# A change to a kernel

A Trainium2 kernel in raw Bass. Each change is traced through the code before it is run; then its result is given, and at the end why.

## The inputs

From the reference program:

~~~python
D_MODEL = 1024
BATCH = 1
SEQ = 256
DEPTH = 2
HEAD_DIM = 64
ROPE_THETA = 10000.0
EPS = 1e-6
SWA_WIDTH = D_MODEL // 2
SWA_Q_HEADS = SWA_WIDTH // HEAD_DIM
SWA_KV_HEADS = SWA_Q_HEADS // 4
SWA_GROUP = SWA_Q_HEADS // SWA_KV_HEADS
WINDOW = 128
BLOCK = 128
DIFF_V_DIM = 2 * HEAD_DIM
DIFF_WIDTH = D_MODEL - SWA_WIDTH
DIFF_HEADS = DIFF_WIDTH // DIFF_V_DIM
MIX_WIDTH = SWA_WIDTH + DIFF_WIDTH
COL_QA = SWA_Q_HEADS * HEAD_DIM
COL_KA = SWA_KV_HEADS * HEAD_DIM
COL_VA = SWA_KV_HEADS * HEAD_DIM
COL_QD = DIFF_HEADS * 2 * HEAD_DIM
COL_KD = DIFF_HEADS * 2 * HEAD_DIM
COL_VD = DIFF_HEADS * DIFF_V_DIM
IN_COLS = COL_QA + COL_KA + COL_VA + COL_QD + COL_KD + COL_VD
SPLITS = [COL_QA, COL_QA + COL_KA, COL_QA + COL_KA + COL_VA,
          COL_QA + COL_KA + COL_VA + COL_QD,
          COL_QA + COL_KA + COL_VA + COL_QD + COL_KD]
D_FF = 3584
N_EXPERTS = 8
TOP_K = 2
MOE_ROWS = 256
N_DENSE = (DEPTH + 1) // 2
N_MOE = DEPTH // 2
N_MOD = 6
def setup_inputs(seed: int = 0) -> dict:
    key = jax.random.key(seed)
    ks = jax.random.split(key, 24)
    f32 = jnp.float32
    nrm = lambda k, shape, s: jax.random.normal(k, shape, f32) * s
    D, F, E = D_MODEL, D_FF, N_EXPERTS
    return {
        "x": nrm(ks[0], (BATCH, SEQ, D), 1.0),
        "c": nrm(ks[1], (BATCH, D), 1.0),
        "positions": jnp.broadcast_to(jnp.arange(SEQ, dtype=jnp.int32)[None, :], (BATCH, SEQ)),
        "ada_w": nrm(ks[2], (DEPTH, D, N_MOD * D), D ** -0.5),
        "ada_b": nrm(ks[3], (DEPTH, N_MOD * D), 0.02),
        "norm_mix_g": 1.0 + nrm(ks[4], (DEPTH, D), 0.02),
        "norm_ffn_g": 1.0 + nrm(ks[5], (DEPTH, D), 0.02),
        "w_in": nrm(ks[6], (DEPTH, D, IN_COLS), D ** -0.5),
        "w_out": nrm(ks[7], (DEPTH, MIX_WIDTH, D), MIX_WIDTH ** -0.5),
        "sink": nrm(ks[8], (DEPTH, SWA_Q_HEADS), 0.5),
        "lam_q1": nrm(ks[9], (DEPTH, HEAD_DIM), 0.1),
        "lam_k1": nrm(ks[10], (DEPTH, HEAD_DIM), 0.1),
        "lam_q2": nrm(ks[11], (DEPTH, HEAD_DIM), 0.1),
        "lam_k2": nrm(ks[12], (DEPTH, HEAD_DIM), 0.1),
        "subln_g": 1.0 + nrm(ks[13], (DEPTH, DIFF_V_DIM), 0.02),
        "ffn_w_gate": nrm(ks[14], (N_DENSE, D, F), D ** -0.5),
        "ffn_w_up": nrm(ks[15], (N_DENSE, D, F), D ** -0.5),
        "ffn_w_down": nrm(ks[16], (N_DENSE, F, D), F ** -0.5),
        "router_w": nrm(ks[17], (N_MOE, D, E), D ** -0.5),
        "moe_w_gate": nrm(ks[18], (N_MOE, E, D, F), D ** -0.5),
        "moe_w_up": nrm(ks[19], (N_MOE, E, D, F), D ** -0.5),
        "moe_w_down": nrm(ks[20], (N_MOE, E, F, D), F ** -0.5),
        "final_g": 1.0 + nrm(ks[21], (D,), 0.02),
    }
def setup_inputs(seed=0):
    import zlib
    import numpy as np
    out = dict(_drawn_inputs(seed))
    spreads = {}
    factors = {'norm_mix_g': 2.72,
     'sink': 64.0,
     'lam_q1': 4.274,
     'lam_q2': 2.974,
     'subln_g': 3.343,
     'final_g': 7.581}
    for name, (base, spread) in spreads.items():
        noise = np.random.default_rng([zlib.crc32(name.encode()), seed]).standard_normal(out[name].shape)
        drawn = base * np.exp(spread * noise) if base else spread * noise
        out[name] = __import__('jax').numpy.asarray(drawn.astype(out[name].dtype))
    for name, factor in factors.items():
        out[name] = (out[name] * factor).astype(out[name].dtype)
    return out
~~~

## The kernel

This version passes the check below. Parts that the changes do not touch are left out, as marked.

~~~python
import collections
import math
from contextlib import ExitStack
import numpy as np
import concourse.bass as bass
from concourse import mybir
ALU = mybir.AluOpType
ACT = mybir.ActivationFunctionType
AX_X = mybir.AxisListType.X
F32 = mybir.dt.float32
F32R = mybir.dt.float32r
I32 = mybir.dt.int32
U32 = mybir.dt.uint32
P = 128
D = 1024
SEQ = 256
DEPTH = 2
NT = SEQ // P
KD = D // P
HEAD = 64
HALF = HEAD // 2
EPS = 1e-6
N_WIN = 8
N_DIFF = 4
# ... lines 25 to 29 left out
HB = BLOCK // 2
N_EXP = 8
MAX_OVER = 5
SCALE = HEAD ** -0.5
# ... lines 34 to 39 left out
IN_CHUNKS = 5
# ... lines 41 to 58 left out
OUT_BANK = {(0, 0): 2, (1, 0): 4, (0, 1): 3, (1, 1): 5}
VECS = 7 * KD
# ... lines 61 to 66 stand in the diff
WIDE = (1024, 1024, 1024, 512)
HU = 256
GU_CHUNKS = (4, 4, 4, 2)
DOWN_CHUNKS = (2, 2, 2, 1)
RAWS = 9
FIRST_USE = (0, 1, 3, 5, 2, 4, 6, 7, 8)
# ... lines 73 to 76 left out
GROUPS = ((0,), (1, 2), (3, 4), (5, 6), (7,))
OVER_PASSES = "AB"
PASS_ROWS = {"A": 64, "B": 64, "X": 32}
SLOT_CAP = [sum(PASS_ROWS[c] for c in passes) for passes in SLOT_PASSES]
# ... lines 81 to 85 left out
GROUP_CAP = [sum(SLOT_CAP[s] for s in group) for group in GROUPS]
GROUP_BASE = [SLOT_BASE[group[0]] for group in GROUPS]
MOST = max(GROUP_CAP)
GROUP_AT = [0, max(GROUP_CAP[0::2])]
ROWS_WIDE = GROUP_AT[1] + max(GROUP_CAP[1::2])
UNIT_BANKS = {"A": (0, 1), "B": (2, 3), "X": (4,)}
TURN_AT = {"A": 1, "B": 3, "X": 4}
STORES = {"A": 2, "B": 2, "X": 4}
DOWN_AT = ({"A": (5, 0)}, {"A": (5, 0), "B": (6, 0), "X": (7, 0)}, {"X": (7, HU)}, {"A": (5, 0), "X": (7, 0)},
           {"X": (7, HU)}, {"A": (5, 0), "B": (6, 0)}, {"A": (7, 0)}, {"A": (5, 0)})
SHARES_BANK = (2, 4)
# ... lines 97 to 103 stand in the diff
    return sum(PASS_ROWS[d] for d in passes[:passes.index(c)])
def step_before(s, n):
# ... lines 106 to 116 left out
def plan_chunks():
    queue, loads, before, plan = list(FIRST_USE), [0] * RAWS, [None] * RAWS, {}
# ... lines 119 to 125 left out
        before[b] = g
# ... lines 127 to 174 left out
        self.sem, self.n = sem, 0
# ... lines 176 to 210 left out
def build(nc, x_in, c_in, positions, inv_freq, ada_w, ada_b, mix_g, ffn_g, w_in, w_out, sink,
# ... lines 212 to 214 left out
    with ExitStack() as ctx:
# ... lines 216 to 220 left out
        def place(name, shape, dtype, at=None):
            words = int(np.prod(shape[1:]))
            size = words * 4
            return nc.alloc_sbuf_tensor_at(name, shape, dtype, offset=region(size) if at is None else at)
# ... lines 225 to 228 left out
        at = region(2 * CH * 4)
# ... lines 230 to 237 left out
        xn = place("xn", [P, NT, D], F32)
        at = region(2 * KD * SEQ * 4)
        hTh = place("hT_hi", [P, KD, SEQ], F32R, at)
        hTl = place("hT_lo", [P, KD, SEQ], F32R, at + KD * SEQ * 4)
        hX = place("hX", [P, KD, ROWS_WIDE], F32, at)
        ysb = place("ysb", [P, 3, 512], F32, at + KD * ROWS_WIDE * 4)
        at = region(3 * 512 * 4)
# ... lines 245 to 253 left out
        at = at_work = region(17 * 1024)
# ... lines 255 to 262 left out
        subg = place("subg", [P, DEPTH, P], F32, at + 15360)
# ... lines 264 to 266 left out
        arg = place("arg", [P, 2, NT, HALF], F32, at + 16896)
        sg = place("sg", [P, 2, HB], F32, at)
# ... lines 269 to 274 stand in the diff
        at_pick = at + 12 * HU * 4
        pick = place("pick", [P, NT, MOST], F32, at_pick)
# ... lines 277 to 279 left out
        ident = place("ident", [P, P], F32)
        iota_row = place("iota_row", [P, MOST], F32)
        ones = place("ones", [P, P], F32)
        before = place("before", [P, P], F32)
# ... lines 284 to 292 left out
        sinks = place("sinks", [P, DEPTH * N_WIN], F32)
        negsink = place("negsink", [P, DEPTH * N_WIN], F32)
        lams = place("lams", [P, 2, DEPTH], F32)
        lame = place("lame", [P, 2, DEPTH], F32)
# ... lines 297 to 303 stand in the diff
        A = place("A", [P, DEPTH, 2, KD], F32)
        half_neg = place("half_neg", [P, 8], F32)
        ssq = place("ssq", [P, NT], F32)
        ms = place("ms", [P, NT], F32)
        rstd = place("rstd", [P, NT], F32)
# ... lines 309 to 319 left out
        lg = place("lg", [P, NT, N_EXP], F32)
# ... lines 321 to 328 left out
        chosen = place("chosen", [P, NT, N_EXP], F32)
        wtmp = place("wtmp", [P, NT, N_EXP], F32)
        posS = place("posS", [P, NT, N_EXP], F32)
# ... lines 332 to 337 left out
        ssq_half = place("ssq_half", [P, NT, 2], F32)
# ... lines 339 to 353 left out
        first = over_gate("first", [P, N_EXP])
# ... lines 355 to 376 left out
        ps = ctx.enter_context(nc.psum_tensor("ps", [P, 8, 512], F32))
        def sem(name):
            return ctx.enter_context(nc.semaphore(name))
        w_loaded = [sem(f"w_loaded{i}") for i in range(RING + 2)]
        rows_loaded, x_loaded = sem("rows_loaded"), sem("x_loaded")
        consts_loaded, late_loaded, steps_loaded = sem("consts_loaded"), sem("late_loaded"), sem("steps_loaded")
        bias_loaded, table_ready = sem("bias_loaded"), sem("table_ready")
        setup_done, vec_silu, vec_ps, vec_cols = sem("setup_done"), sem("vec_silu"), sem("vec_ps"), sem("vec_cols")
        arg_ready, sin_done, lam_dot, lam_exp = sem("arg_ready"), sem("sin_done"), sem("lam_dot"), sem("lam_exp")
        hi_done, lo_done, parts_used = sem("hi_done"), sem("lo_done"), sem("parts_used")
        half_loaded, lead_mod, lead_turned, lead_ps = (
            sem("half_loaded"), sem("lead_mod"), sem("lead_turned"), sem("lead_ps"))
        ada_used, mod_ready, cols_ps, cols_ready = sem("ada_used"), sem("mod_ready"), sem("cols_ps"), sem("cols_ready")
        gate_mix, gate_ff = sem("gate_mix"), sem("gate_ff")
        sq_done, ms_done, rstd_done, xn_done = sem("sq_done"), sem("ms_done"), sem("rstd_done"), sem("xn_done")
        tr_ps, tr_copied, tr_hi, tr_lo = sem("tr_ps"), sem("tr_copied"), sem("tr_hi"), sem("tr_lo")
        proj_ps, rope_done = sem("proj_ps"), sem("rope_done")
        qkT_ps, qkT_even, qkT_odd = sem("qkT_ps"), sem("qkT_even"), sem("qkT_odd")
        s_ps, max_done, exp_done, probs_done = sem("s_ps"), sem("max_done"), sem("exp_done"), sem("probs_done")
        pt_ps, pt_done, o_ps, o_done = sem("pt_ps"), sem("pt_done"), sem("o_ps"), sem("o_done")
        dsq_done, dms_done, drstd_done, mix_done = sem("dsq_done"), sem("dms_done"), sem("drstd_done"), sem("mix_done")
        wo_ps, x_mixed = sem("wo_ps"), sem("x_mixed")
# ... lines 399 to 405 stand in the diff
        m_loaded = [sem(f"m_loaded{i}") for i in range(RAWS)]
        moe_done, dest_ready, rows_filled = sem("moe_done"), sem("dest_ready"), sem("rows_filled")
        y_last, y_got, y_early, half_sq = sem("y_last"), sem("y_got"), sem("y_early"), sem("half_sq")
        def signals(name, loaded):
            return Signals(loaded, *(sem(name + what) for what in Signals._fields[1:]))
        over_less, over_picked = sem("over_less"), sem("over_picked")
        main = signals("m_", m_loaded)
        over = signals("o_", [sem(f"o_loaded{i}") for i in range(OVER_RING)])
        pick_last, turned_pick, pick_copied, last_ps = (
            sem("pick_last"), sem("turned_pick"), sem("pick_copied"), sem("last_ps"))
# ... lines 416 to 449 left out
            return t[:].rearrange("p (k g n) -> p k g n", g=2, n=WIDE[n])
# ... lines 451 to 456 stand in the diff
        hg_ff = [t[:].rearrange("p c (k g n) -> p c k g n", k=4, g=2) for t in (Hg, Lg)]
# ... lines 458 to 461 left out
        def token_part(a, i):
            t, q = i // 2, i % 2
            return a[:, 4 * q:4 * q + 4, t * P:t * P + P]
# ... lines 465 to 648 left out
        def _(pool):
# ... lines 650 to 676 left out
            def spread_gate(layer, which):
                r, done = 1 + which, (gate_mix, gate_ff)[which]
# ... lines 679 to 710 left out
        def _(act):
            for t in range(NT):
                act.dma_start(x[:, t, :], x_in[0, t * P:t * P + P, :]).then_inc(x_loaded, 16)
# ... lines 714 to 717 left out
            def high(q, wslot, hslot, off, n, loaded, freed):
# ... lines 719 to 721 left out
                act.activation(halves(hslot)[0][:, off:off + n], W[:, wslot, off:off + n],
                               ACT.Copy).then_inc(hi_done, 1)
            def straight(kind, layer, c):
# ... lines 725 to 734 stand in the diff
                act.wait_ge(moe_done, i + 1)
                act.activation(xn[:, t, cols], x[:, t, cols], ACT.Square, scale=D ** -0.5,
                               accum_out=ssq_half[:, t, h:h + 1]).then_inc(half_sq, 1)
            def turned_high(n, i):
                if n % 3 == 1:
                    act.wait_ge(tr_ps, TURNS * n + i + 1)
                    src = turned_rows(n, i)
                else:
                    act.wait_ge(tr_copied, copied(n, i))
                    src = tmp_part(i)
                act.activation(token_part(hTh, i), src, ACT.Copy).then_inc(tr_hi, 1)
            def lead_turned_high(p):
                i = LEAD_UNITS[p]
                act.wait_ge(tr_copied, p + 1)
                act.activation(token_part(hTh, i), tmp_part(p), ACT.Copy).then_inc(tr_hi, 1)
# ... lines 750 to 757 left out
            def attention(layer):
# ... lines 759 to 762 left out
                for j in range(PAIRS + 2):
                    if j in (5, 9):
                        t = j // 4 - 1
                        act.wait_ge(o_done, PAIRS * layer + 4 * t + 2)
                        for h in range(N_DIFF):
                            at = WIN_WIDTH + h * P
                            act.activation(qk[:, t, h * P:h * P + P], xn[:, t, at:at + P], ACT.Square,
                                           accum_out=ssq_d[:, N_DIFF * t + h:N_DIFF * t + h + 1]).then_inc(dsq_done, 1)
# ... lines 771 to 854 left out
            def silu(sig, z, n):
# ... lines 856 to 862 left out
                i.then_inc(sig.silu, 1)
            def turned_units(sig, z, n):
                j = 4 if n < NPH - 1 else 2
                act.wait_ge(sig.turned, z.at(n))
# ... lines 867 to 869 left out
                for c in z.passes:
                    if c != "X":
                        i = act.activation(maT[:, c == "B", 0:j, :],
                                           ps[:, TURN_AT[c], 0:j * P].rearrange("p (j n) -> p j n", n=P), ACT.Copy)
                i.then_inc(sig.copied, 1)
            def modulated_rows(sig, count, at, n, banks):
                act.wait_ge(sig.gathered, count)
                for k in range(KD):
                    a = act.activation(hX[:, k, at:at + n], gathered_at(n, banks, k), ACT.Identity,
# ... lines 879 to 885 stand in the diff
                    r = pass_row(z.passes, c)
                    for h in range(STORES[c]):
                        n, w = PASS_ROWS[c], D // STORES[c]
                        src = ysbX[n * h:n * h + n, :] if c == "X" else ysb[n * h:n * h + n, z.down_at[c][0] - 5, :]
                        act.dma_start(to(r, n, slice(w * h, w * h + w)), src).then_inc(sig.stored, 16)
# ... lines 891 to 893 left out
            def step(s, n):
                z = MainSlot(s)
                if n == NPH - 1 and s == GROUPS[GROUP_OF[s]][-1]:
                    if s < LAST:
                        modulated_group(GROUP_OF[s] + 1, GATHER_BANKS[GROUP_OF[s]])
                    else:
                        act.wait_ge(turned_pick, 1)
                        act.activation(pickT[:], ps[:, 2, 0:NT * P].rearrange("p (t n) -> p t n", t=NT),
                                       ACT.Copy).then_inc(pick_copied, 1)
# ... lines 903 to 907 left out
            def overflow():
                any_over = act.value_load(table[0:1, 1, 0:1], min_val=0, max_val=1)
                with act.If(any_over > 0):
                    with act.Fori(0, MAX_OVER) as o:
                        used = act.value_load(table[0:1, 1, bass.ds(o, 1)], min_val=0, max_val=1)
                        with act.If(used > 0):
                            z = OverSlot(o)
                            modulated_rows(over, o + 1, z.rows_at, OVER_CAP, OVER_GATHER)
# ... lines 916 to 918 left out
                            store_rows(over, z, lambda r, n, cols: y_over[bass.ds(o, 1), r:r + n, cols].rearrange(
# ... lines 920 to 926 stand in the diff
                        overflow()
                    step(s, n)
            square(0, 0)
            square(0, 1)
# ... lines 931 to 950 left out
            act.dma_start(rw[:], router_w[0].rearrange("(k p) e -> p k e", p=P)).then_inc(late_loaded, 16)
            act.dma_start(fing[:], final_g.partition_broadcast(P)).then_inc(late_loaded, 16)
# ... lines 953 to 958 left out
            turned_high(1, 2)
            turned_high(1, 3)
            act.wait_ge(ada_used, ADA_FIRST + 4)
# ... lines 962 to 968 stand in the diff
            act.wait_ge(gate_mix, 8 * 16)
            act.wait_ge(gate_ff, 8 * 16)
            for dst, src in bias_loads(1, slice(1, 3)):
                act.dma_start(dst, src).then_inc(bias_loaded, 16)
            turned_high(2, 0)
# ... lines 974 to 981 left out
            turned_high(3, 3)
# ... lines 983 to 985 left out
            attention(1)
# ... lines 987 to 998 stand in the diff
            for i in range(2 * NT):
                square_half(i)
        @block.vector
        def _(dve):
            step = Count(dve_step)
            def then(instruction):
                dve.wait_ge(dve_step, step.mark(instruction))
            def low(q, wslot, hslot, off, n):
# ... lines 1007 to 1009 left out
                dve.tensor_tensor(lo[:, at], W[:, wslot, at], hi[:, at].bitcast(F32),
                                  ALU.subtract).then_inc(lo_done, 1)
# ... lines 1012 to 1114 left out
            def mean_square(n, i):
                t = tiles_of(n)[i]
                dve.wait_ge(sq_done, NT * n + i + 1)
                dve.tensor_scalar(ms[:, t:t + 1], ssq[:, t:t + 1], 1.0 / D, EPS, ALU.mult, ALU.add).then_inc(ms_done, 1)
            def normal(n, i):
                t = tiles_of(n)[i]
                dve.wait_ge(rstd_done, NT * n + i + 1)
                if n < 4:
                    dve.tensor_scalar(xn[:, t, :], x[:, t, :], rstd[:, t:t + 1], None, ALU.mult).then_inc(xn_done, 1)
                else:
                    for h in range(2):
                        cols = slice(512 * h, 512 * h + 512)
                        dve.scalar_tensor_tensor(out=xn[:, t, cols], in0=x[:, t, cols], scalar=rstd[:, t:t + 1],
                                                 in1=fing[:, cols], op0=ALU.mult, op1=ALU.mult).then_inc(out_ready, 1)
            def turned_copy(n, i):
                layer, f, q = n // 3, 1 if n % 3 else 0, i % 2
                dve.wait_ge(tr_ps, TURNS * n + i + 1)
                if i >= 2:
                    dve.wait_ge(tr_hi, TURNS * n + i - 1)
                    dve.wait_ge(tr_lo, TURNS * n + i - 1)
                for kk in range(4):
                    kd = 4 * q + kk
                    a = dve.tensor_scalar(tmp_part(i)[:, kk, :], turned_rows(n, i)[:, kk, :], A[:, layer, f, kd:kd + 1],
                                          modc[:, layer, 3 * f, kd:kd + 1], ALU.mult, ALU.add)
                a.then_inc(tr_copied, 1)
            def turned_low(n, i):
                dve.wait_ge(tr_hi, TURNS * n + i + 1)
                src = turned_rows(n, i) if n % 3 == 1 else tmp_part(i)
                dve.tensor_tensor(token_part(hTl, i), src, token_part(hTh, i).bitcast(F32),
                                  ALU.subtract).then_inc(tr_lo, 1)
# ... lines 1145 to 1334 left out
            def picks(pick_rel, n, between):
# ... lines 1336 to 1338 left out
                for t in range(NT):
                    i = dve.scalar_tensor_tensor(out=pick[:, t, 0:n], in0=iota_row[:, 0:n],
                                                 scalar=pick_rel[:, t, 1:2], in1=pick[:, t, 0:n],
                                                 op0=ALU.is_equal, op1=ALU.add)
# ... lines 1343 to 1349 stand in the diff
                dve.wait_ge(sig.silu, z.at(n))
# ... lines 1351 to 1356 left out
                i.then_inc(sig.act, 1)
            def output_rows(sig, z):
                a = wide_passes(z.passes)
                dve.wait_ge(sig.used, z.used("down", NPH - 1, 0))
# ... lines 1361 to 1368 left out
            def output_main(s):
                if s:
                    dve.wait_ge(main.stored, STORED[s])
                output_rows(main, MainSlot(s)).then_inc(main.y, 1)
# ... lines 1373 to 1385 left out
            def overflow():
                any_over = dve.value_load(table[0:1, 1, 0:1], min_val=0, max_val=1)
                with dve.If(any_over > 0):
                    with dve.Fori(0, MAX_OVER) as o:
# ... lines 1390 to 1396 stand in the diff
                            picks(over_rel, OVER_CAP, half_picked).then_inc(over.pick, 1)
                            dve.wait_ge(over.pick, o + 1)
# ... lines 1399 to 1402 left out
                            dve.wait_ge(main.stored, STORED[LAST])
# ... lines 1404 to 1406 left out
            def gates_of_rows():
                dve.wait_ge(gate_ff, 8 * 16 * DEPTH)
                for h in range(2):
                    rows = slice(HEAD * h, HEAD * h + HEAD)
                    dve.tensor_copy(gate2[rows, :], gate[rows, 1, 512 * h:512 * h + 512])
                for q in range(4):
                    rows = slice(32 * q, 32 * q + 32)
# ... lines 1414 to 1432 left out
            def last_slot():
                for i in range(2 * NT):
                    t, h = tiles_of(2 * DEPTH)[i // 2], i % 2
                    cols = slice(512 * h, 512 * h + 512)
                    dve.wait_ge(last_ps, i + 1)
                    dve.tensor_tensor(x[:, t, cols], x[:, t, cols], ps[:, LAST_BANK[i], :], ALU.add).then_inc(moe_done, 1)
# ... lines 1439 to 1443 left out
            def last_mean(i):
                t = tiles_of(2 * DEPTH)[i]
                dve.wait_ge(half_sq, 2 * i + 2)
                dve.tensor_scalar(ms[:, t:t + 1], ssq_half[:, t, 1:2], ssq_half[:, t, 0:1], EPS,
                                  ALU.add, ALU.add).then_inc(ms_done, 1)
            def dense_out(t):
# ... lines 1450 to 1454 left out
                for h in range(2):
# ... lines 1456 to 1465 stand in the diff
                if t:
                    dve.tensor_tensor(dlt[:], mv[:, :, 1], mv[:, :, 0], ALU.subtract).then_inc(gap_ready, 1)
                for r in range(2):
                    i = dve.tensor_scalar(oh[:, t, r, :], iota_row[:, 0:N_EXP], mf[:, t, r:r + 1], None, ALU.is_equal)
                then(i)
                c = dve.tensor_tensor(chosen[:, t, :], oh[:, t, 0, :], oh[:, t, 1, :], ALU.add)
                c.then_inc(chosen_ready, 1)
            def places():
                dve.wait_ge(pos_ps, 1)
                for t in range(NT):
# ... lines 1476 to 1487 stand in the diff
                then(dve.reciprocal(w12[:, 0, :], den2[:]))
                then(dve.tensor_tensor(w12[:, 1, :], w12[:, 0, :], edl[:], ALU.mult))
            def rows_of_tokens():
                wide = [P, N_EXP, N_EXP]
                numbers = iota_row[:, 0:N_EXP]
# ... lines 1493 to 1615 left out
            turned_low(1, 2)
            turned_low(1, 3)
            low_part(FF_BASE[0], 0, 0)
# ... lines 1619 to 1626 stand in the diff
            low_part(FF_BASE[0], 0, 2)
            turned_copy(2, 0)
            turned_copy(2, 1)
            turned_low(2, 0)
            turned_low(2, 1)
# ... lines 1632 to 1648 left out
            dve.wait_ge(gate_mix, 8 * 16 * DEPTH)
            mixed(1, 0)
# ... lines 1651 to 1673 stand in the diff
            last_slot()
        @block.tensor
        def _(pe):
# ... lines 1677 to 1689 left out
            def keep(n, bank):
                for _ in range(n):
                    pe.matmul(ps[:, bank, 0:P], ident[:], ident[:], start=True, stop=True)
            def lead_chunk(n):
# ... lines 1694 to 1698 left out
                rows = lead_block(n)[0]
# ... lines 1700 to 1705 left out
            def lead_columns(n):
                rows, block, cols = lead_block(n)
# ... lines 1708 to 1734 left out
            def turn_rows_of(n, i):
                t, q = i // 2, i % 2
                pe.wait_ge(xn_done, {0: 0, 2: 2, 3: 4, 5: 6}[n] + t + 1) if n % 3 != 1 else None
                for kk in range(4):
                    at = (4 * q + kk) * P
                    mm = pe.transpose(turned_rows(n, i)[:, kk, :], xn[:, t, at:at + P], ident[:])
                mm.then_inc(tr_ps, 1)
# ... lines 1742 to 1884 left out
            def dense():
# ... lines 1886 to 1915 left out
                def last():
# ... lines 1917 to 1937 left out
                    turn_rows_of(3, 1)
                    down(2, (1,), b, False)
                    down(3, (0, 1), b, False)
                first()
# ... lines 1942 to 1967 stand in the diff
                    for t in range(NT):
                        mm = pe.matmul(gathered_at(n, banks, k), xn[:, t, k * P:k * P + P], pick[:, t, 0:n],
                                       start=(t == 0), stop=(t == NT - 1))
                mm.then_inc(sig.gathered, 1)
            def unit_sums(sig, z, n, between=None):
                per = CH // (2 * WIDE[n])
                parts = [(c, b) for b in range(2 if n < NPH - 1 else 1) for c in z.passes if c != "X"]
                parts += [("X", 0)] if "X" in z.passes else []
# ... lines 1976 to 1981 stand in the diff
                        bank, r = UNIT_BANKS[c][b], z.rows_at + pass_row(z.passes, c)
                        if not waited and bank in TURN_AT.values():
                            pe.wait_ge(sig.copied, z.at(n) - 1)
                            waited = True
                        rows = PASS_ROWS[c]
# ... lines 1987 to 1997 left out
                    mm.then_inc(sig.used, 1)
# ... lines 1999 to 2009 left out
            def down_sums(sig, z, n):
# ... lines 2011 to 2015 left out
                for i in range(DOWN_CHUNKS[n]):
                    buffer = z.buffer("down", n, i)
                    pe.wait_ge(sig.loaded[buffer], z.loaded("down", n, i))
                    for c in z.passes:
                        rows = PASS_ROWS[c]
                        w = rows * D // P
                        bank, col = z.down_at[c]
                        for j in range(4):
                            q = 4 * i + j
                            if c != "X":
                                stationary = maT[:, c == "B", 2 * i + j % 2, HEAD * (j // 2):HEAD * (j // 2) + HEAD]
                            elif n < NPH - 1:
                                stationary = maTX[:, q % 2, 32 * (q // 2):32 * (q // 2) + 32]
                            else:
                                stationary = maTX[:, 0, 32 * q:32 * q + 32]
                            for quarter in range(4):
                                g, half = quarter // (rows // 32), quarter % (rows // 32)
                                mm = pe.matmul(ps[32 * quarter:32 * quarter + 32, bank, col:col + w],
# ... lines 2034 to 2036 left out
                                               skip_group_check=True)
                    mm.then_inc(sig.used, 1)
            def step(s, n):
                z, j = MainSlot(s), GROUP_OF[s]
                def next_rows():
                    gather(main, j + 2, GROUP_CAP[j + 1], GATHER_BANKS[j])
                def last_picks():
                    pe.wait_ge(pick_last, 1)
# ... lines 2045 to 2052 stand in the diff
                    down_sums(main, MainSlot(t), m)
                turn_units(main, z, n)
                if n == NPH - 1 and s >= LAST - 1:
                    down_sums(main, z, n)
            def overflow():
                any_over = pe.value_load(table[0:1, 1, 0:1], min_val=0, max_val=1)
                with pe.If(any_over > 0):
                    with pe.Fori(0, MAX_OVER) as o:
                        used = pe.value_load(table[0:1, 1, bass.ds(o, 1)], min_val=0, max_val=1)
# ... lines 2062 to 2068 stand in the diff
                            turn_units(over, z, 0)
                            for n in range(1, NPH):
                                unit_sums(over, z, n)
                                down_sums(over, z, n - 1)
                                turn_units(over, z, n)
# ... lines 2074 to 2080 stand in the diff
                        overflow()
                    step(s, n)
                pe.wait_ge(pick_copied, 1)
                pe.wait_ge(y_last, 1)
                for i in range(4):
                    t, h = tiles_of(2 * DEPTH)[i // 2], i % 2
                    rows = slice(HEAD * h, HEAD * h + HEAD)
# ... lines 2088 to 2091 left out
            pe.transpose(ps[:, 3, 0:VECS], vecrows[:], ident[0:VECS, 0:VECS]).then_inc(vec_ps, 1)
# ... lines 2093 to 2110 left out
            pe.wait_ge(cols_ready, 1)
            for c, t in IN_ORDER[4:]:
                project("in", 0, c, t)
            def mixed(layer):
# ... lines 2115 to 2119 left out
                pe.wait_ge(o_done, PAIRS * (layer + 1))
                turn_rows_of(n + 1, 2)
# ... lines 2122 to 2132 stand in the diff
            project("in", 1, 0, 0)
            keep(7, 4)
            project("in", 1, 1, 0, range(0, 4))
            pe.wait_ge(cols_ready, 3)
            turn_rows_of(3, 2)
            turn_rows_of(3, 3)
            project("in", 1, 1, 0, range(4, KD))
# ... lines 2140 to 2156 stand in the diff
        "router_w", "moe_w_gate", "moe_w_up", "moe_w_down", "final_g"]
def kernel(**inputs):
# ... lines 2159 to 2172 left out
~~~

## The check

Each version is built for the chip and then run in the instruction-level simulator with its race detector on. The run must end, and the outputs must be finite and agree with the reference within bounds. A version can fail by a data race, a semaphore race, a deadlock, NaN or inf, wrong values, a read of memory that it has not written, or a refusal by the build. The simulator fills memory that was never written with NaN and refuses most reads of bytes that still belong to an earlier tile.

## Change 1, to the kernel above

~~~diff
--- before.py
+++ after.py
@@ -61,6 +61,7 @@
 LEAD = [(s, a) for s in range(2) for a in (1, 0)]
 LEAD_BANK = [(0, 1), (4, 6)]
 LEAD_UNITS = [0, 2, 1, 3]
+LOGIT_BANK = (4, 6)
 TURNS = 2 * NT
 TURN_BANK = [[4, 5, 6, 7], [4, 5, 6, 7], [0, 1, 2, 3]]
 NPH = 4
@@ -97,7 +98,7 @@
 DOWN_FREE = (0, 1, 0, 3, 0, 4, 5, 6)
 OVER_DOWN_AT = {"A": (5, 0), "B": (6, 0)}
 GATHER_BANKS = ((2, 3, 6, 7), (0, 1, 2, 3), (0, 1, 2, 3), (4,))
-FIRST_GATHER = (2,)
+FIRST_GATHER = (2, 3, 6, 7)
 OVER_GATHER = (2, 3)
 STEPS = [(s, n) for group in GROUPS for n in range(NPH) for s in group]
 def pass_row(passes, c):
@@ -269,6 +270,7 @@
         act_sb = place("act", [P, 2, HB], F32, at + 2048)
         aTh = place("actT_hi", [P, 2, 2, P], F32R, at + 4096)
         aTl = place("actT_lo", [P, 2, 2, P], F32R, at + 6144)
+        xT = place("xT", [P, KD, SEQ], F32, at)
         m_sg = place("m_sg", [P, 4, HU], F32, at)
         m_act = place("m_act", [P, 4, HU], F32, at + 4 * HU * 4)
         maT = place("m_actT", [P, 2, 4, P], F32, at + 8 * HU * 4)
@@ -297,7 +299,9 @@
         neglam = place("neglam", [P, DEPTH], F32)
         subgs = place("subgs", [P, DEPTH, P], F32)
         rw = place("rw", [P, KD, N_EXP], F32)
-        rwhl = place("rwhl", [P, KD, 2, N_EXP], F32R)
+        rwA = place("rwA", [P, KD, N_EXP], F32)
+        rwS = place("rwS", [P, KD, N_EXP], F32)
+        shift_logits = place("shift_logits", [P, N_EXP], F32)
         tri = place("tri", [P, N_EXP + 1, N_EXP], F32)
         by_rank = place("by_rank", [P, 2, N_EXP], F32)
         modc = place("modc", [P, DEPTH, 6, KD], F32)
@@ -399,7 +403,9 @@
         gu_ps, silu_done, act_done = sem("gu_ps"), sem("silu_done"), sem("act_done")
         at_ps, at_hi, at_lo = sem("at_ps"), sem("at_hi"), sem("at_lo")
         x_ffn, tile_ps = sem("x_ffn"), sem("tile_ps")
-        rw_hi, rw_lo, logit_ps = sem("rw_hi"), sem("rw_lo"), sem("logit_ps")
+        router_ready, shift_ps, logit_ps = sem("router_ready"), sem("shift_ps"), sem("logit_ps")
+        ffn_sq, xt_ps, xt_done = sem("ffn_sq"), sem("xt_ps"), sem("xt_done")
+        first_gathered, first_rows = sem("first_gathered"), sem("first_rows")
         gap_ready, gap_exp, chosen_ready, pos_ps = (
             sem("gap_ready"), sem("gap_exp"), sem("chosen_ready"), sem("pos_ps"))
         dve_step, out_ready, out_written = sem("dve_step"), sem("out_ready"), sem("out_written")
@@ -451,6 +457,9 @@
         pair_banks = ps.rearrange("p (a b) n -> p a b n", b=2)
         def wide_passes(passes):
             return sum(c != "X" for c in passes)
+        def first_row(k):
+            at = (k % 2) * GROUP_CAP[0]
+            return ps[:, FIRST_GATHER[k // 2], at:at + GROUP_CAP[0]]
         def gathered_at(n, banks, k):
             per = 512 // n
             return ps[:, banks[k // per], (k % per) * n:(k % per) * n + n]
@@ -725,10 +734,20 @@
                 for q, wslot, hslot, off, n, freed in straight_parts(kind, layer, c):
                     high(q, wslot, hslot, off, n, plan[(kind, layer, c)][2], freed)
             def square(n, i):
-                done, first, step = ((x_loaded, 16 * NT, 0), (x_mixed, 2, 2), (x_ffn, 2, 2), (x_mixed, 6, 2))[n]
+                done, first, step = ((x_loaded, 16 * NT, 0), (x_mixed, 2, 2), (x_ffn, 2, 2))[n]
                 t = tiles_of(n)[i]
                 act.wait_ge(done, first + i * step)
                 act.activation(xn[:, t, :], x[:, t, :], ACT.Square, accum_out=ssq[:, t:t + 1]).then_inc(sq_done, 1)
+            def ffn_square(i):
+                t, h = i // 2, i % 2
+                cols = slice(512 * h, 512 * h + 512)
+                act.wait_ge(x_mixed, 5 + i)
+                act.activation(xn[:, t, cols], x[:, t, cols], ACT.Square, scale=D ** -0.5,
+                               accum_out=ssq_half[:, t, h:h + 1]).then_inc(ffn_sq, 1)
+            def copy_x(i):
+                act.wait_ge(xt_ps, i + 1)
+                act.activation(token_part(xT, i), ps[:, i, :].rearrange("p (k n) -> p k n", k=4),
+                               ACT.Copy).then_inc(xt_done, 1)
             def square_half(i):
                 t, h = tiles_of(2 * DEPTH)[i // 2], i % 2
                 cols = slice(512 * h, 512 * h + 512)
@@ -879,7 +898,7 @@
                                        bias=modc[:, 1, 3, k:k + 1], scale=A[:, 1, 1, k:k + 1])
                 a.then_inc(sig.rows, 1)
             def modulated_group(j, banks):
-                modulated_rows(main, j + 1, GROUP_AT[j % 2], GROUP_CAP[j], banks)
+                modulated_rows(main, j, GROUP_AT[j % 2], GROUP_CAP[j], banks)
             def store_rows(sig, z, to):
                 act.wait_ge(sig.y, z.s + 1)
                 for c in z.passes:
@@ -920,7 +939,13 @@
                                 "a p n -> p (a n)"))
             def experts():
                 act.wait_ge(gate_ff, 8 * 16 * DEPTH)
-                modulated_group(0, FIRST_GATHER)
+                for k in range(KD):
+                    if k % 2 == 0:
+                        act.wait_ge(first_gathered, k // 2 + 1)
+                    a = act.activation(hX[:, k, 0:GROUP_CAP[0]], first_row(k), ACT.Identity,
+                                       bias=modc[:, 1, 3, k:k + 1], scale=A[:, 1, 1, k:k + 1])
+                    if k % 2:
+                        a.then_inc(first_rows, 1)
                 for s, n in STEPS:
                     if (s, n) == (LAST, 0):
                         act.wait_ge(table_ready, 1)
@@ -962,7 +987,6 @@
             high_part(FF_BASE[0], plan["dense"], 0, 0)
             high_part(FF_BASE[0], plan["dense"], 0, 1)
             act.wait_ge(late_loaded, 32)
-            act.activation(rwhl[:, :, 0, :], rw[:], ACT.Copy).then_inc(rw_hi, 1)
             square(1, 0)
             high_part(FF_BASE[0], plan["dense"], 0, 2)
             act.wait_ge(cols_ps, 2)
@@ -987,12 +1011,9 @@
             straight("out", 1, 1)
             turned_high(4, 2)
             turned_high(4, 3)
-            square(3, 0)
-            turned_high(5, 0)
-            turned_high(5, 1)
-            square(3, 1)
-            turned_high(5, 2)
-            turned_high(5, 3)
+            for i in range(2 * NT):
+                ffn_square(i)
+                copy_x(i)
             act.wait_ge(gap_ready, 1)
             act.activation(edl[:], dlt[:], ACT.Exp).then_inc(gap_exp, 1)
             experts()
@@ -1343,7 +1364,10 @@
                 return i
             def picks_of(j):
                 then(dve.tensor_scalar(rel[:], dest_f[:], -float(GROUP_BASE[j]), None, ALU.add))
-                dve.wait_ge(main.gathered, j)
+                if j == 1:
+                    dve.wait_ge(first_gathered, KD // 2)
+                else:
+                    dve.wait_ge(main.gathered, j - 1)
                 picks(rel, GROUP_CAP[j], then).then_inc(main.pick, 1)
             def gated(sig, z, n):
                 a, b = wide_passes(z.passes), 2 if n < NPH - 1 else 1
@@ -1390,7 +1414,7 @@
                         used = dve.value_load(table[0:1, 1, bass.ds(o, 1)], min_val=0, max_val=1)
                         with dve.If(used > 0):
                             z = OverSlot(o)
-                            dve.wait_ge(main.gathered, len(GROUPS))
+                            dve.wait_ge(main.gathered, len(GROUPS) - 1)
                             def half_picked(i):
                                 i.then_inc(over_picked, 1)
                                 dve.wait_ge(over_picked, o + 1)
@@ -1456,10 +1480,20 @@
                     cols = slice(512 * h, 512 * h + 512)
                     then(dve.tensor_tensor(tmp_row[:, h, :], ps[:, 2 * t + h, :], gate[:, 1, cols], ALU.mult))
                     dve.tensor_tensor(x[:, t, cols], x[:, t, cols], tmp_row[:, h, :], ALU.add).then_inc(x_ffn, 1)
+            def ffn_mean(t):
+                dve.wait_ge(ffn_sq, 2 * t + 2)
+                dve.tensor_scalar(ms[:, t:t + 1], ssq_half[:, t, 1:2], ssq_half[:, t, 0:1], EPS,
+                                  ALU.add, ALU.add).then_inc(ms_done, 1)
+            def router():
+                dve.wait_ge(late_loaded, 32)
+                for to, by in ((rwA, A[:, 1, 1, :]), (rwS, modc[:, 1, 3, :])):
+                    i = dve.tensor_tensor(to[:], rw[:], by.unsqueeze(2).broadcast_to([P, KD, N_EXP]), ALU.mult)
+                i.then_inc(router_ready, 1)
             def chosen_of(t):
                 dve.wait_ge(logit_ps, t + 1)
-                then(dve.tensor_copy(lg[:, t, :], ps[:, 4 + t, 0:N_EXP]))
-                then(dve.tensor_tensor(lg[:, t, :], lg[:, t, :], ps[:, 4 + t, N_EXP:2 * N_EXP], ALU.add))
+                dve.wait_ge(rstd_done, NT * 3 + t + 1)
+                then(dve.scalar_tensor_tensor(out=lg[:, t, :], in0=ps[:, LOGIT_BANK[t], 0:N_EXP], scalar=rstd[:, t:t + 1],
+                                              in1=shift_logits[:], op0=ALU.mult, op1=ALU.add))
                 then(dve.max(mv[:, t, :], lg[:, t, :]))
                 then(dve.max_index(mi[:, t, :], mv[:, t, :], lg[:, t, :]))
                 then(dve.tensor_copy(mf[:, t, :], mi[:, t, :]))
@@ -1476,12 +1510,12 @@
                     i = dve.scalar_tensor_tensor(out=wtmp[:, t, :], in0=ps[:, 5, t * N_EXP:t * N_EXP + N_EXP],
                                                  scalar=1.0, in1=chosen[:, t, :], op0=ALU.add, op1=ALU.mult)
                 then(i)
-                then(dve.tensor_scalar(posS[:], wtmp[:], -1.0, None, ALU.add))
                 n = SLOT_CAP[0]
                 for t in range(NT):
-                    i = dve.tensor_scalar(pick[:, t, 0:n], iota_row[:, 0:n], posS[:, t, N_EXP - 1:N_EXP], None,
-                                          ALU.is_equal)
+                    i = dve.tensor_scalar(pick[:, t, 0:n], iota_row[:, 0:n], wtmp[:, t, N_EXP - 1:N_EXP], -1.0,
+                                          ALU.subtract, ALU.is_equal)
                 i.then_inc(main.pick, 1)
+                then(dve.tensor_scalar(posS[:], wtmp[:], -1.0, None, ALU.add))
             def shares():
                 dve.wait_ge(gap_exp, 1)
                 then(dve.tensor_scalar(den2[:], edl[:], 1.0, None, ALU.add))
@@ -1619,8 +1653,6 @@
             mixed(0, 1)
             low_part(FF_BASE[0], 0, 1)
             mean_square(1, 0)
-            dve.wait_ge(rw_hi, 1)
-            dve.tensor_tensor(rwhl[:, :, 1, :], rw[:], rwhl[:, :, 0, :].bitcast(F32), ALU.subtract).then_inc(rw_lo, 1)
             normal(1, 0)
             mixed(0, 2)
             mod_columns(1)
@@ -1651,23 +1683,18 @@
             turned_low(4, 2)
             turned_low(4, 3)
             mixed(1, 1)
-            mean_square(3, 0)
-            normal(3, 0)
+            ffn_mean(0)
             mixed(1, 2)
             mod_columns(3)
-            turned_copy(5, 0)
-            turned_copy(5, 1)
+            router()
+            normal(3, 0)
             mixed(1, 3)
-            turned_low(5, 0)
-            turned_low(5, 1)
-            mean_square(3, 1)
+            dve.wait_ge(shift_ps, 1)
+            then(dve.tensor_copy(shift_logits[:], ps[:, 4, N_EXP:2 * N_EXP]))
+            chosen_of(0)
+            ffn_mean(1)
+            chosen_of(1)
             normal(3, 1)
-            turned_copy(5, 2)
-            turned_copy(5, 3)
-            turned_low(5, 2)
-            turned_low(5, 3)
-            chosen_of(0)
-            chosen_of(1)
             places()
             experts()
             dve.wait_ge(late_loaded, 32)
@@ -1942,26 +1969,45 @@
                 with pe.Fori(0, NB - 2) as j:
                     one(j + 1)
                 last()
+            def turn_x(i):
+                t, q = i // 2, i % 2
+                pe.wait_ge(x_mixed, 5 + i)
+                for kk in range(4):
+                    at = (4 * q + kk) * P
+                    mm = pe.transpose(ps[:, i, kk * P:kk * P + P], x[:, t, at:at + P], ident[:])
+                mm.then_inc(xt_ps, 1)
+            def shift_sums():
+                pe.wait_ge(router_ready, 1)
+                for k in range(KD):
+                    mm = pe.matmul(ps[:, 4, N_EXP:2 * N_EXP], ones[:], rwS[:, k, :], start=(k == 0), stop=(k == KD - 1))
+                mm.then_inc(shift_ps, 1)
             def logits(t):
-                pe.wait_ge(rw_lo, 1)
                 tok = slice(t * P, t * P + P)
                 for k in range(KD):
                     if k % 4 == 0:
-                        pe.wait_ge(tr_lo, TURNS * 5 + 2 * t + k // 4 + 1)
-                    for i, a in enumerate((hTh, hTl)):
-                        mm = pe.matmul(ps[:, 4 + t, 0:2 * N_EXP], a[:, k, tok],
-                                       rwhl[:, k, :, :].rearrange("p a n -> p (a n)"),
-                                       start=(k == 0 and i == 0), stop=(k == KD - 1 and i == 1))
+                        pe.wait_ge(xt_done, 2 * t + k // 4 + 1)
+                    mm = pe.matmul(ps[:, LOGIT_BANK[t], 0:N_EXP], xT[:, k, tok], rwA[:, k, :],
+                                   start=(k == 0), stop=(k == KD - 1))
                 mm.then_inc(logit_ps, 1)
-            def positions_of():
-                pe.wait_ge(chosen_ready, 2)
+            def positions_of(t):
+                pe.wait_ge(chosen_ready, t + 1)
                 at = [slice(i * N_EXP, i * N_EXP + N_EXP) for i in range(3)]
-                pe.matmul(ps[:, 5, at[0]], before[:], chosen[:, 0, :], start=True, stop=True)
-                for i, first in ((1, ones), (2, ones)):
-                    pe.matmul(ps[:, 5, at[i]], first[:], chosen[:, 0, :], start=True, stop=False)
-                    mm = pe.matmul(ps[:, 5, at[i]], (before if i == 1 else ones)[:], chosen[:, 1, :],
-                                   start=False, stop=True)
-                mm.then_inc(pos_ps, 1)
+                for i, stationary in enumerate(((before, ones, ones), (None, before, ones))[t]):
+                    if stationary is not None:
+                        mm = pe.matmul(ps[:, 5, at[i]], stationary[:], chosen[:, t, :], start=(t == 0 and i == 0),
+                                       stop=(t == 1 or i == 0), skip_group_check=True)
+                if t:
+                    mm.then_inc(pos_ps, 1)
+            def first_gather():
+                n = GROUP_CAP[0]
+                pe.wait_ge(xn_done, 2 * (DEPTH + 1) + 2)
+                pe.wait_ge(main.pick, 1)
+                for k in range(KD):
+                    for t in range(NT):
+                        mm = pe.matmul(first_row(k), xn[:, t, k * P:k * P + P], pick[:, t, 0:n],
+                                       start=(t == 0), stop=(t == NT - 1))
+                    if k % 2:
+                        mm.then_inc(first_gathered, 1)
             def gather(sig, count, n, banks):
                 pe.wait_ge(sig.pick, count)
                 for k in range(KD):
@@ -1976,6 +2022,8 @@
                 for i in range(GU_CHUNKS[n]):
                     buffer = z.buffer("gu", n, i)
                     pe.wait_ge(sig.loaded[buffer], z.loaded("gu", n, i))
+                    if sig is main and (z.s, n) == (0, 0):
+                        pe.wait_ge(first_rows, i + 1)
                     weights = gu_view(raw[buffer], n)
                     waited = i > 0 or (n == 0 and (sig is over or z.s == 0))
                     for c, b in parts:
@@ -2045,8 +2093,8 @@
                     for t in range(NT):
                         mm = pe.transpose(ps[:, 2, t * P:t * P + P], pickw[:, t, :], ident[:])
                     mm.then_inc(turned_pick, 1)
-                if (s, n) == (GROUPS[j][0], 0):
-                    pe.wait_ge(main.rows, j + 1)
+                if j and (s, n) == (GROUPS[j][0], 0):
+                    pe.wait_ge(main.rows, j)
                 ends = n == NPH - 1 and s == GROUPS[j][-1]
                 unit_sums(main, z, n, (next_rows if s < LAST else last_picks) if ends else None)
                 for t, m in step_before(s, n):
@@ -2062,7 +2110,7 @@
                         with pe.If(used > 0):
                             z = OverSlot(o)
                             pe.wait_ge(main.y, LAST)
-                            pe.wait_ge(main.rows, len(GROUPS))
+                            pe.wait_ge(main.rows, len(GROUPS) - 1)
                             gather(over, o + 1, OVER_CAP, OVER_GATHER)
                             pe.wait_ge(over.rows, o + 1)
                             unit_sums(over, z, 0)
@@ -2074,7 +2122,7 @@
                             down_sums(over, z, NPH - 1)
                             pe.wait_ge(over.y, o + 1)
             def experts():
-                gather(main, 1, GROUP_CAP[0], FIRST_GATHER)
+                first_gather()
                 for s, n in STEPS:
                     if (s, n) == (LAST, 0):
                         pe.wait_ge(table_ready, 1)
@@ -2122,11 +2170,17 @@
                 turn_rows_of(n + 1, 3)
                 project("out", layer, 1, 0)
                 project("out", layer, 0, 1)
+                if layer:
+                    turn_x(0)
+                    turn_x(1)
                 pe.wait_ge(tr_lo, TURNS * (n + 1) + TURNS)
                 mod_columns(2 * layer + 1)
                 project("out", layer, 1, 1, range(0, 4))
-                turn_rows_of(n + 2, 0)
-                turn_rows_of(n + 2, 1)
+                if layer:
+                    turn_x(2)
+                else:
+                    turn_rows_of(n + 2, 0)
+                    turn_rows_of(n + 2, 1)
                 project("out", layer, 1, 1, range(4, KD))
             mixed(0)
             dense()
@@ -2140,17 +2194,15 @@
             for c, t in IN_ORDER[2:]:
                 project("in", 1, c, t)
             mixed(1)
-            pe.wait_ge(cols_ready, 4)
-            keep(8, 7)
+            shift_sums()
             logits(0)
-            keep(2, 7)
-            turn_rows_of(5, 2)
-            turn_rows_of(5, 3)
-            keep(12, 7)
+            turn_x(3)
             logits(1)
-            keep(6, 7)
-            positions_of()
-            keep(3, 7)
+            keep(8, 1)
+            positions_of(0)
+            keep(6, 1)
+            positions_of(1)
+            keep(6, 1)
             experts()
 _INS = ["x", "c", "positions", "inv_freq", "ada_w", "ada_b", "norm_mix_g", "norm_ffn_g", "w_in", "w_out",
         "sink", "lam_q1", "lam_k1", "lam_q2", "lam_k2", "subln_g", "ffn_w_gate", "ffn_w_up", "ffn_w_down",
~~~

### Trace

1. The diff, in order.
   - `LOGIT_BANK = (4, 6)` is new. `FIRST_GATHER` grows from bank 2 to banks 2, 3, 6, 7.
   - `xT` [P,8,256] F32 overlays the work region at `at`. `rwhl` goes; `rwA`, `rwS`, `shift_logits` come.
   - Semaphores: `rw_hi`, `rw_lo` go; `router_ready`, `shift_ps`, `ffn_sq`, `xt_ps`, `xt_done`, `first_gathered`, `first_rows` come.
   - `first_row(k)` addresses two 64-column blocks per bank.
   - ACT: `square(3)` and `turned_high(5)` give way to `ffn_square`, `copy_x`; `modulated_group` counts shift by one; the first rows are modulated in pairs.
   - DVE: `picks_of` and overflow counts shift; `ffn_mean`, `router`, new `chosen_of` and `places`; the tail of layer 1 is reordered.
   - PE: `turn_x` (banks 0-3), `shift_sums` (bank 4, columns 8:16), `logits` (banks 4, 6), split `positions_of` (bank 5), `first_gather`, count shifts, `keep` on bank 1.

2. Space. `rwhl` was 8·2·8·4 = 512 bytes; the replacements are 256 + 256 + 32 = 544. `xT` takes 8192 bytes of a 17408-byte region and `pick` starts at 12288, so the two do not overlap. Growth is 32 bytes: closed.

3. Is anything live under `xT` at `copy_x(0)`? It waits `xt_ps` 1. `turn_x(0)` stands after `project("out", layer, 0, 1)`, which uses tile 1 of the finished layer-1 mixing. For n=4, `turned_high` and `turned_low` take `turned_rows`, not `tmp_part`. Later, `m_sg` is overwritten only after unit sums that follow `logits(1)` on PE. The printed lines show no live bytes there.

4. Banks of `turn_x`. Banks 0 and 1 are those of the removed `turn_rows_of(5, 0)` and `(5, 1)`. Bank 2 held output (0,0), read by the fifth `x_mixed`; `turn_x(2)` waits for 7. Bank 3 held (0,1), read by the seventh; `turn_x(3)` waits for 8. `keep(8, 1)` follows `logits(0)`, whose k=4 wait is `xt_done` 2, so ACT has left bank 1. Closed.

5. `xn` and the mean. `ffn_square(0)` waits `x_mixed` 5; that projection needed tile 0's transposes, so PE has read `xn` tile 0. `ffn_square(2)` waits 7, after the tile 1 transposes. `ffn_mean(0)` waits `ffn_sq` 2, `ffn_mean(1)` waits 4. `scale=D ** -0.5` squares to 1/D and the two halves plus EPS give the mean. `normal(3, t)` follows `rstd_done` 7 and 8; `first_gather` waits `xn_done` 2·3+2 = 8, the last of eight normals. Closed.

6. Deadlock walk.
   - DVE `mixed(1,0)` gives 5. ACT then stops at `copy_x(0)` until PE passes the (0,1) projection; `turned_low(4,3)` stands before DVE's next ACT wait.
   - `turn_x(1)` needs 6, from `mixed(1,1)`. `ffn_mean(0)` needs `ffn_square(1)`, which needs 6 and `copy_x(0)`: available.
   - `mixed(1,2)` gives 7 and frees `turn_x(2)`. `router` frees `shift_sums`. `mixed(1,3)` gives 8, freeing `ffn_square(3)` and `turn_x(3)`.
   - `chosen_of(0)` needs `logit_ps` 1, which needs `xt_done` 2. `chosen_of(1)` needs `xt_done` 4 and `rstd_done` 8. No cycle.

7. Router arithmetic. `rwA` = rw·A against raw `xT` is scaled by `rstd`. `ones` against `rwS` sums shift·rw over partitions and k into every row. This is the expanded modulated norm. `scalar_tensor_tensor` takes one PSUM tensor, its other tensor in SBUF: legal. The end of `mod_columns` is left out; the earlier `turned_copy(5, 0)` read the same A and modc next.

8. `positions_of`. At t=0 `at[0]` has start and clears bank 5's bits; `at[1]` and `at[2]` find bits clear and overwrite. At t=1 `before` and `ones` add. The Trainium skill's PSUM page allows one `first_mm` for groups at disjoint columns. Nothing writes bank 5 between. `mixed(1,3)` read bank 5 before `chosen_of(0)`. `chosen_of(1)` reads bank 6, apart from this. Closed.

9. First rows. GROUP_CAP[0] is 64, so `first_row(7)` is bank 7, columns 64:128. PE increments `first_gathered` after odd k, and ACT reads a bank only after its pair. Chunk i of slot 0 needs k = 2i, 2i+1 and waits `first_rows` i+1; all four waits precede the next gather into 2, 3, 6, 7. `picks_of(1)` waits `first_gathered` 4; for j=2 it waits `main.gathered` 1, from group 1. ACT and PE use j likewise; the final value is 4. `iota - wtmp == -1` equals the old test on exact small integers. Closed.

10. Bank 4. PE issues `shift_sums()`, writing `ps[:, 4, N_EXP:2 * N_EXP]`, then directly `logits(0)`, writing `ps[:, LOGIT_BANK[t], 0:N_EXP]`, also bank 4. DVE does `dve.wait_ge(shift_ps, 1)` and `tensor_copy(shift_logits[:], ps[:, 4, N_EXP:2 * N_EXP])`. Does anything hold `logits(0)` until that copy ends? Its waits are `xt_done` 1 and 2, met through `copy_x(0)` and `copy_x(1)`, which depend only on `x_mixed` 5 and 6. Neither follows the copy. `logit_ps` orders only the later read in `chosen_of(0)`. So PE may write bank 4 on all partitions while DVE reads it.

11. Do disjoint columns excuse this? The Trainium skill's PSUM page says that a TensorE write and a VectorE read in one bank and quadrant collide even at different addresses, and asks for semaphores by bank. The start of `logits(0)` clears bits, not data, so values alone would survive in sequence.

12. Does the existing kernel order by bank? Slot 3 uses `"X": (7, 0)`, width 32·1024/128 = 256; slot 2 used `(7, HU)`, columns 256:512. Column overlap alone would require only slot 1 to be out, count 2, yet `DOWN_FREE[3]` is 3. The code applying it is left out, but the constant fits ordering by whole bank.

13. Weighing. Values, counts, space and progress all close. The one open pair is DVE's copy of the shift sums against PE's `logits(0)` in bank 4. DVE reaches the copy after `mixed(1,3)` and PE goes on straight after `shift_ps`, so overlap is likely. Whether a detector faults disjoint columns leaves some doubt. The forecast is a bank conflict.

Verdict before the run: it fails with a data race (chance of passing: 36 in 100).

### Result

The version failed with a data race.

~~~text
PsumBankConflict: PSUM bank conflict (core 0): DVE READ(ps) and the earlier PE WRITE(ps) both use PSUM bank 4, partitions 0-31, and nothing orders them: the earlier instruction is PE instruction #2504 and engine DVE is only synchronized with PE instructions through #2496.
Prior Instruction I-6587 :  PE Matmult out=[dt.float32@ps_set+2048:[[4096, 128], [1, 8]]] in=[dt.float32@rwA_124_set+56:[[64, 128], [1, 8]], dt.float32@xT_97_set+1792:[[2048, 128], [1, 128]]] start_tensor_calc=False stop_tensor_calc=True tile_size=(128, 128) tile_position=(0, 0)  update:S[logit_ps]++1
Current Instruction I-3882 : DVE TensorCopy wait:S[shift_ps]>=1 out=[dt.float32@shift_logits_126_set:[[8, 128], [1, 8]]] in=[dt.float32@ps_set+2056:[[4096, 128], [1, 8]]]  update:S[dve_step]++1
~~~

## Trying a fix

Step 10 found it: ps_set+2048 is the last `logits(0)` write (#2504, rwA+56 for k=7), and ps_set+2056 is the `shift_logits` copy, synchronized only through #2496. The copy needs a bank PE leaves alone; bank 7 keeps `logits(0)` from waiting behind `mixed(1, 3)`.

~~~diff
--- before.py
+++ after.py
@@ -1691,5 +1691,5 @@
             mixed(1, 3)
             dve.wait_ge(shift_ps, 1)
-            then(dve.tensor_copy(shift_logits[:], ps[:, 4, N_EXP:2 * N_EXP]))
+            then(dve.tensor_copy(shift_logits[:], ps[:, 7, N_EXP:2 * N_EXP]))
             chosen_of(0)
             ffn_mean(1)
@@ -1980,5 +1980,5 @@
                 pe.wait_ge(router_ready, 1)
                 for k in range(KD):
-                    mm = pe.matmul(ps[:, 4, N_EXP:2 * N_EXP], ones[:], rwS[:, k, :], start=(k == 0), stop=(k == KD - 1))
+                    mm = pe.matmul(ps[:, 7, N_EXP:2 * N_EXP], ones[:], rwS[:, k, :], start=(k == 0), stop=(k == KD - 1))
                 mm.then_inc(shift_ps, 1)
             def logits(t):
~~~

PE's `tr_lo` wait in `mixed` covers the earlier bank 7 transposes, and `router_ready` follows `mod_columns(3)` on DVE, should that use bank 7. After `shift_sums`, bank 7 is next written by `first_gather`, whose `xn_done` wait for 8 follows the copy. Counts and space stay unchanged. The risks are an unprinted bank 7 user and a second conflict hidden behind this one; a pass is more likely. Chance of passing: 80 in 100.

The patched version passed the check.

The run confirms that moving both accesses to bank 7 removes the reported conflict and that no second one hid behind it; the patched version was not run on a chip. The patch cures the fault, adds no wait and gives up no part of the change. "The copy needs a bank PE leaves alone" is too strong: a wait on the copy before `logits(0)` would also order them.

## Why change 1 failed

The rule that decides the case is in the Trainium skill's PSUM page: guard by bank and quadrant, not by address.

A chip would be harmed where the accesses overlap: the same page reports PSUM_COLLISION, status 1004, and wrong read data. In the kernel before the change one sum per tile filled all 16 columns, tiles had separate banks, and DVE read after `logit_ps`.

The trace in hindsight. Step 10 decided it, and step 11 gave the rule.

The result settles step 13's open doubt: the detector faults disjoint columns of one bank. Step 12 leaned on left-out uses of `DOWN_FREE` and is only supporting evidence; it did not weigh the zeros at slots 2 and 4. Step 3 rests on printed lines alone for what lies under `xT`, and step 7 on an unseen end of `mod_columns`. The patched version differs from the failing one only in the bank of the shift sums, and its pass shows no failure for the closings in steps 2 to 9.

To carry over. When a change puts a second PE sum into unused columns of a PSUM bank, check that every other engine's read of the first sum is ordered against every PE write to the same bank and quadrant, after it or before it; a semaphore raised by the first sum orders only the matmuls up to it.
